# A change to a kernel

A Trainium2 kernel in raw Bass. Each change is traced through the code before it is run; then its result is given, and at the end why.

## The inputs

From the reference program:

~~~python
D_MODEL = 1024
BATCH = 1
SEQ = 256
DEPTH = 1
DEC_BATCH = 8
DEC_SEQ = 4
PAST_LEN = 2048
PAGE_SIZE = 128
D_MIX = D_MODEL
D_RET = D_MIX // 2
D_MOBA = D_MIX - D_RET
RET_HEADS = 4
RET_DK = D_RET // RET_HEADS
RET_DV = D_RET // RET_HEADS
RET_CHUNK = 128
MOBA_HEADS = 8
MOBA_HD = D_MOBA // MOBA_HEADS
MOBA_BLOCK = 256
MOBA_TOPK = 3
MOBA_Q_BLOCK = 64
N_EXPERTS = 32
TOP_K = 4
D_FF = D_MODEL
SWIGLU_LIMIT = 7.0
SWIGLU_ALPHA = 1.702
ROPE_BASE = 10000.0
EPS = 1e-5
D_IN = 4 * D_RET + 3 * D_MOBA
SPLIT_POINTS = (D_RET, 2 * D_RET, 3 * D_RET, 4 * D_RET, 4 * D_RET + D_MOBA, 4 * D_RET + 2 * D_MOBA)
NEG = -1e30
kernel_name = 'hymba_retention_moba_moe_step'
_drawn_inputs = setup_inputs
def setup_inputs(seed: int = 0) -> dict:
    key = jax.random.key(seed)
    ks = jax.random.split(key, 18)
    f32 = jnp.float32
    n_pages = PAST_LEN // PAGE_SIZE
    n_used = DEC_BATCH * n_pages
    n_phys = n_used + n_used // 4
    def nrm(k, shape, s):
        return jax.random.normal(k, shape, f32) * s
    return {
        'x_prompt': nrm(ks[0], (BATCH, SEQ, D_MODEL), 1.0),
        'x_sample': nrm(ks[1], (DEC_BATCH, DEC_SEQ, D_MODEL), 1.0),
        'cache_k': nrm(ks[2], (DEPTH, n_phys, PAGE_SIZE, MOBA_HEADS, MOBA_HD), 1.0),
        'cache_v': nrm(ks[3], (DEPTH, n_phys, PAGE_SIZE, MOBA_HEADS, MOBA_HD), 1.0),
        'state_ret': nrm(ks[4], (DEPTH, DEC_BATCH, RET_HEADS, RET_DK, RET_DV), 0.3),
        'page_table': jax.random.permutation(ks[5], n_phys)[:n_used].reshape(DEC_BATCH, n_pages).astype(jnp.int32),
        'norm1_g': 1.0 + nrm(ks[6], (DEPTH, D_MODEL), 0.02),
        'w_in': nrm(ks[7], (DEPTH, D_MODEL, D_IN), D_MODEL ** -0.5),
        'ret_norm_g': 1.0 + nrm(ks[8], (DEPTH, D_RET), 0.02),
        'w_out': nrm(ks[9], (DEPTH, D_MIX, D_MODEL), D_MIX ** -0.5),
        'norm2_g': 1.0 + nrm(ks[10], (DEPTH, D_MODEL), 0.02),
        'router_w': nrm(ks[11], (DEPTH, D_MODEL, N_EXPERTS), D_MODEL ** -0.5),
        'router_b': nrm(ks[12], (DEPTH, N_EXPERTS), 0.01),
        'w_gate_up': nrm(ks[13], (DEPTH, N_EXPERTS, D_MODEL, 2 * D_FF), D_MODEL ** -0.5),
        'b_gate_up': nrm(ks[14], (DEPTH, N_EXPERTS, 2 * D_FF), 0.01),
        'w_down': nrm(ks[15], (DEPTH, N_EXPERTS, D_FF, D_MODEL), D_FF ** -0.5),
        'b_down': nrm(ks[16], (DEPTH, N_EXPERTS, D_MODEL), 0.01),
        'final_norm_g': 1.0 + nrm(ks[17], (D_MODEL,), 0.02),
    }
def setup_inputs(seed=0):
    import zlib
    import numpy as np
    out = dict(_drawn_inputs(seed))
    spreads = {}
    factors = {'b_gate_up': 8.0, 'b_down': 8.0, 'final_norm_g': 2.853}
    for name, (base, spread) in spreads.items():
        noise = np.random.default_rng([zlib.crc32(name.encode()), seed]).standard_normal(out[name].shape)
        drawn = base * np.exp(spread * noise) if base else spread * noise
        out[name] = __import__('jax').numpy.asarray(drawn.astype(out[name].dtype))
    for name, factor in factors.items():
        out[name] = (out[name] * factor).astype(out[name].dtype)
    return out
~~~

## The kernel

This version passes the check below. Parts that the changes do not touch are left out, as marked.

~~~python
from contextlib import ExitStack
import numpy as np
import concourse.bass as bass
from concourse import mybir
F32 = mybir.dt.float32
I32 = mybir.dt.int32
U32 = mybir.dt.uint32
ALU = mybir.AluOpType
ACT = mybir.ActivationFunctionType
AXX = mybir.AxisListType.X
P = 128
D = 1024
# ... lines 13 to 17 left out
TILES = 3
TOK = LP + NS
COLS = (P, P, NS)
E = 32
# ... lines 22 to 45 left out
def shape_constants():
# ... lines 47 to 89 left out
    valid = np.ones((P, TILES))
    valid[NS:, 2] = 0.0
    put("before8", np.tile(np.tril(np.ones((8, 8)), -1).reshape(1, 64), (P, 1)))
# ... lines 93 to 95 left out
    put("earlier", np.triu(np.ones((P, P)), 1))
    put("ones", np.ones((P, P)))
# ... lines 98 to 126 left out
def build_kernel(nc, t, table, outs):
    with ExitStack() as ctx:
# ... lines 129 to 131 left out
        late_cols = sum(c for _, c in table.values()) - ncols
        WORDS = 53176
        arena = ctx.enter_context(nc.sbuf_tensor("arena", [P, WORDS], F32))
        psum = ctx.enter_context(nc.psum_tensor("psum", [P, 8, 512], F32))
# ... lines 136 to 189 left out
        Q = cur; cur += 3328
# ... lines 191 to 249 left out
        picked = at(Q + 936, TILES, E)
# ... lines 251 to 254 left out
        before = at(Q + 1114, 2, 64)
# ... lines 256 to 266 left out
        iota, earlier, ones = late_const("iota"), late_const("earlier"), late_const("ones")
# ... lines 268 to 310 left out
        wo_full, y_zero, y_ready, y_std, y_rstd, hn_ready = map(sem, (
            "wo_full", "y_zero", "y_ready", "y_std", "y_rstd", "hn_ready"))
        lg_full, d4_ready, e4_ready, gates_ready, rank_full = map(sem, (
            "lg_full", "d4_ready", "e4_ready", "gates_ready", "rank_full"))
# ... lines 315 to 343 left out
        def _(pe):
            A = Ring((0, 1), a_full, a_empty)
            V = Ring((2, 3), d_full, d_empty)
            mm, tr = nc.tensor.matmul, nc.tensor.transpose
# ... lines 348 to 360 left out
            def stay_awake(bank, times):
                for _ in range(times):
                    mm(psum[:, bank, :].rearrange("p (a b) -> p a b", a=4), ident,
                       ident.unsqueeze(1).broadcast_to([P, 4, P]), start=True, stop=True)
            pe.wait_ge(consts_in, 16)
            stay_awake(5, 2)
# ... lines 367 to 372 left out
            for tile in range(2):
                stay_awake(5, 2)
# ... lines 375 to 377 left out
            stay_awake(5, 2)
# ... lines 379 to 382 left out
            def sample_part(b):
# ... lines 384 to 386 left out
                for k in range(KC):
                    for j in range(4):
                        last = mm(psum[NS * j:NS * (j + 1), A.bank(), 0:P],
# ... lines 390 to 392 left out
            def k_unit(u):
# ... lines 394 to 401 left out
                for x in range(4):
                    for c in range(4):
                        last = mm(psum[NS * c:NS * (c + 1), bank, P * (n % 4):P * (n % 4 + 1)],
# ... lines 405 to 407 left out
            def prompt_part(b, tile):
# ... lines 409 to 414 left out
                for k in range(KC):
                    last = mm(psum[:, bank, :], h_t[:, k, tile * P:(tile + 1) * P],
# ... lines 417 to 426 left out
            stay_awake(5, 2)
# ... lines 428 to 444 left out
            for g in range(2):
                for c in range(4):
                    last = mm(psum[NS * c:NS * (c + 1), 5, NS * g:NS * (g + 1)],
# ... lines 448 to 462 left out
            def p_transposes(v):
                g, q = v // 4, v % 4
                pe.wait_ge(probs_ready, g + 1)
                n = transposes(A, [s_raw[:, g, 512 * q + 256 * x + r:512 * q + 256 * (x + 1):2]
                                   for x in range(2) for r in range(2)])
                mark[f"pt{v}"] = (a_full, n)
                return n
            def own_transposes(g):
# ... lines 471 to 474 left out
                for s in range(4):
                    last = mm(psum[NS * s:NS * (s + 1), V.bank(), P:P + 1], ident[:, s::4], sm[:, g, 50:51],
                              start=True, stop=True)
                return V.filled(last)
            def values(v, n_pt, n_own=None):
                g, q = v // 4, v % 4
                pe.wait_ge(a_empty, n_pt)
                if q == 0:
                    pe.wait_ge(s_evac, 8)
                    pe.wait_ge(d_empty, n_own)
                    pe.wait_ge(mvs_ready, 1)
                    for s in range(4):
                        mm(psum[NS * s:NS * (s + 1), 6 + g, :], pt_own[0:NS, g, s::4],
                           mv_s[0:NS, :], start=True, stop=False, skip_group_check=True)
                for x in range(2):
                    n = 2 * v + x
                    pe.wait_ge(v_in[n % 3], 64 * (n // 3 + 1))
                    for r in range(2):
                        for s in range(4):
                            j = 2 * x + r
                            last = mm(psum[NS * s:NS * (s + 1), 6 + g, :],
                                      pt_sb[:, v % 2, j * P + s:(j + 1) * P:4],
                                      v_raw(n)[:, s, 512 * r:512 * (r + 1)], start=False,
                                      stop=q == 3 and j == 3, skip_group_check=True)
                    last.then_inc(v_used, 1)
# ... lines 500 to 508 left out
            pt = p_transposes(0)
            po = own_transposes(0)
            for u in range(6):
                V.wait_empty(pe)
                heads = HEADS0[4 * u:4 * u + 4] if u < 2 else HEADS1[2 * (u - 2):2 * (u - 2) + 2]
                for n, h in enumerate(heads):
                    r = 64 * (h % 2)
                    tile, w = (0, P) if u < 2 else (1, LP)
                    last = mm(psum[:, V.bank(), n * w:(n + 1) * w],
# ... lines 518 to 520 left out
            values(0, pt, po)
            prompt_part(6, 0)
            pt = p_transposes(1)
            values(1, pt)
# ... lines 525 to 528 left out
            pt = p_transposes(2)
            values(2, pt)
# ... lines 531 to 537 left out
            for half, ring in ((0, A), (1, V)):
                ring.wait_empty(pe)
                b = ring.bank()
                for c in range(2):
                    for u in range(2):
# ... lines 543 to 545 left out
                        mm(o[:, 0:P], z[:, 2, 0, 64 * h:64 * (h + 1)], pt_prompt[:, n0, :],
                           start=True, stop=True)
                        mm(o[:, P:LP], z[:, 2, 0, 64 * h:64 * (h + 1)], pt_prompt[:, n1, :],
                           start=True, stop=False)
                        last = mm(o[:, P:LP], z[:, 2, 1, 64 * h:64 * (h + 1)],
# ... lines 551 to 564 left out
            pt = p_transposes(3)
            values(3, pt)
            evacuated(rt)
            sc = []
            for tile in range(3):
# ... lines 570 to 572 left out
                for h in range(RH):
                    last = mm(psum[0:w, V.bank(), h * w:(h + 1) * w], rk_t[:, h, lo:lo + w],
# ... lines 575 to 580 left out
            for tile, ring in ((0, A), (1, V)):
                ring.wait_empty(pe)
                for h in range(RH):
                    last = mm(psum[:, ring.bank(), h * P:(h + 1) * P], k_dec[:, tile, h, :],
# ... lines 585 to 589 left out
            pt = p_transposes(4)
            values(4, pt, po)
            o_transposes(0)
            pt = p_transposes(5)
            def output_part(tile, half, bank, chunks):
                for k in chunks:
                    last = mm(psum[:, bank, :], mix_t[:, k, tile * P:(tile + 1) * P],
# ... lines 597 to 599 left out
            def output_sample(half):
                A.wait_empty(pe)
                for k in range(KC):
                    for j in range(4):
                        last = mm(psum[NS * j:NS * (j + 1), A.bank(), 0:P], mix_t[:, k, LP:TOK],
                                  win[:, (7 + half) % 3, k, j * P:(j + 1) * P],
                                  start=k == 0, stop=k == KC - 1)
                mark[f"w_out_s{half}"] = (a_empty, A.filled(last))
            def retention_output(tile):
                A.wait_empty(pe)
                for h in range(RH):
                    o = psum[:, A.bank(), h * P:(h + 1) * P]
                    last = mm(o, sc_p[:, tile, h, :], z_rv[:, tile, h * P:(h + 1) * P],
                              start=True, stop=tile == 0, skip_group_check=True)
                    if tile == 1:
                        last = mm(o, qd_t[:, h, :], st1[:, h, :], start=False, stop=True,
                                  skip_group_check=True)
                mark["ret_out"] = (a_empty, A.filled(last))
            def sample_retention_output():
                A.wait_empty(pe)
                o = [psum[NS * h:NS * (h + 1), A.bank(), 0:P] for h in range(RH)]
                for h in range(RH):
                    mm(o[h], sc_s[0:NS, h, :], z_rv[0:NS, 2, h * P:(h + 1) * P],
                       start=True, stop=False, skip_group_check=True)
                for s in range(SEQS):
                    for h in range(RH):
                        last = mm(o[h], qdm_flat[:, h, NS * s:NS * (s + 1)], state[:, s, h, :],
                                  start=False, stop=s == SEQS - 1, skip_group_check=True)
                A.filled(last)
            pe.wait_ge(d_empty, sc[2])
            pe.wait_ge(state_in, 16)
            sample_retention_output()
            values(5, pt)
            def sample_state(h):
                pe.wait_ge(vblk_ready, h + 1)
                for half in range(2):
                    V.wait_empty(pe)
                    last = mm(psum[:, V.bank(), :], k_dec[0:NS, 2, h, :],
                              v_blk[0:NS, 4 * half:4 * half + 4, :], start=True, stop=True)
                    V.filled(last)
                mark[f"vblk{h}"] = (V.full, V.n)
            attention, retention = range(4, 8), range(4)
            pe.wait_ge(s_evac, 8)
            evacuated(prompt_mix)
            pe.wait_ge(win_in[1], 16 * 3)
            sample_state(0)
            pt = p_transposes(6)
            values(6, pt)
            sample_state(1)
            output_part(0, 0, 4, attention)
# ... lines 650 to 655 stand in the diff
            pe.wait_ge(o_norm, 1)
# ... lines 657 to 664 stand in the diff
                r = COLS[tile]
                ret_mix.append((ring, transposes(ring, [tmp[0:r, tile, c, :] for c in range(4)], r)))
            mark["ret_mix"] = [(r.full, n) for r, n in ret_mix]
            o_transposes(1)
            def logits(tile):
                w = COLS[tile]
                for k in range(KC):
                    last = mm(psum[0:w, LOGITS[tile], E * tile:E * (tile + 1)], h2_t[:, k, tile * P:tile * P + w],
                              rw[:, k, :], start=k == 0, stop=k == KC - 1)
                return last
            def norm_transposes(tile):
                for ring, k0 in ((A, 0), (V, 4)):
                    transposes(ring, [hn[:, tile, k * P:(k + 1) * P] for k in range(k0, k0 + 4)])
            evacuated(ret_mix[:1])
            output_part(0, 0, 4, retention).then_inc(wo_full, 1)
            output_part(0, 1, 6, retention).then_inc(wo_full, 1)
            pe.wait_ge(a_empty, A.n)
            pe.wait_ge(d_empty, V.n)
            output_sample(0)
            output_sample(1)
            output_part(1, 0, 5, retention).then_inc(wo_full, 1)
            output_part(1, 1, 7, attention)
            output_part(1, 1, 7, retention).then_inc(wo_full, 1)
            mark["w_out"] = (wo_full, 4)
            pe.wait_ge(hn_ready, 1)
            norm_transposes(0)
# ... lines 691 to 708 stand in the diff
                          skip_group_check=True, **flags)
            pe.wait_ge(picked_ready, 2)
            count(0, earlier, 0, start=True, stop=True)
# ... lines 712 to 720 stand in the diff
                    for bank in range(2):
                        cols = slice(512 * bank + 256 * kk + m, 512 * bank + 256 * (kk + 1), 2)
                        o = psum[:, 6 + bank, P * (2 * kk + m):P * (2 * kk + m + 1)]
                        for tile in range(2):
                            mm(o, hn[:, tile, cols], sel[:, tile].rearrange("p a b -> p (a b)"),
                               start=tile == 0, stop=False, skip_group_check=True)
                    for bank in range(2):
                        cols = slice(512 * bank + 256 * kk + m, 512 * bank + 256 * (kk + 1), 2)
                        o = psum[:, 6 + bank, P * (2 * kk + m):P * (2 * kk + m + 1)]
                        rows = slice(NS * bank, NS * (bank + 1))
                        last = mm(o, hn[rows, 2, cols], sel[rows, 2].rearrange("p a b -> p (a b)"),
                                  start=False, stop=True, skip_group_check=True)
                if kk == 1:
                    last.then_inc(xt_full, 1)
            def combine(m, units):
                for u in units:
                    tile, half = u // 2, u % 2
                    if u >= 2:
                        pe.wait_ge(comb_added, m * 5 + (u - 1))
                    if u < 4:
                        last = mm(psum[:, 3 + half, :], sgt[:, P * tile:P * (tile + 1)],
                                  out2[:, 512 * half:512 * (half + 1)], start=True, stop=True)
                    else:
                        for j in range(4):
                            last = mm(psum[NS * j:NS * (j + 1), 3, 0:256], sgt[:, 2 * P:2 * P + NS],
                                      out2[:, 256 * j:256 * (j + 1)], start=True, stop=True)
                    last.then_inc(comb_full, 1)
            def bias(n, e):
                pe.wait_ge(u_read, n * 2 + (e + 1))
                for b, g in ((0, 0), (1, 1), (0, 1), (1, 0)):
                    mm(psum[64 * g:64 * (g + 1), b, :], esel[E * b:E * (b + 1), e, :],
                       bgu[E * b:E * (b + 1), g, :], start=True, stop=False, skip_group_check=True)
            def turn_a(n, e):
                pe.wait_ge(a_ready, n * 2 + (e + 1))
                for m in range(4):
                    last = tr(psum[:, 5, P * m:P * (m + 1)], a_sb[:, m::4], ident)
                last.then_inc(at_full, 1)
            def place_y(m, halves):
                pe.wait_ge(sgt_ready, m + 1)
                pe.wait_ge(comb_added, m * 5)
                for tile, half in halves:
                    mm(psum[:, TAIL_BANKS[tile][half], :], ident, y[:, tile, 512 * half:512 * (half + 1)],
                       start=True, stop=False, skip_group_check=True)
                mm(psum[:, 0, 0:256], ident, y_quarters, start=True, stop=False, skip_group_check=True)
            def combine_last(m):
# ... lines 766 to 769 left out
                def token_tile(tile, half):
                    return mm(psum[:, TAIL_BANKS[tile][half], :], sgt[:, P * tile:P * (tile + 1)],
                              out2[:, 512 * half:512 * (half + 1)], start=False, stop=True,
                              skip_group_check=True)
                for j in range(4):
                    last = mm(psum[NS * j:NS * (j + 1), 0, 0:256], sgt[:, 2 * P:2 * P + NS],
# ... lines 776 to 780 left out
                mm(psum[:, 5, 0:1], same_row, stat[:, 52:53],
# ... lines 782 to 785 left out
            def pair(n, landed, ahead):
# ... lines 787 to 789 left out
                for e in range(2):
                    lhs = slice(SLOTS * e, SLOTS * (e + 1))
                    for kk in range(4):
                        slot, value = landed(PARTS * e + kk)
                        pe.wait_ge(wt_in[slot], value)
                        for m in range(2):
                            for b in range(2):
                                for g in range(2):
                                    c = 1024 * g + 512 * b
                                    last = mm(psum[64 * g:64 * (g + 1), b, :], xt[:, 2 * kk + m, lhs],
# ... lines 800 to 824 left out
                    for q in range(2):
                        slot, value = landed(PARTS * e + 4 + q)
                        pe.wait_ge(wt_in[slot], value)
                        for m in range(4):
                            for g in range(2):
                                last = mm(psum[64 * g:64 * (g + 1), 2, :],
# ... lines 831 to 834 left out
            def last_pair(n, landed):
                pe.wait_ge(xt_ready, n + 1)
                pe.wait_ge(esel_ready, n + 1)
                def gates(e):
                    lhs = slice(SLOTS * e, SLOTS * (e + 1))
                    for kk in range(4):
                        slot, value = landed(4 * e + kk)
                        pe.wait_ge(wt_in[slot], value)
                        for m in range(2):
                            for b in range(2):
                                for g in range(2):
                                    c = 1024 * g + 512 * b
                                    last = mm(psum[64 * g:64 * (g + 1), 6 * e + b, :], xt[:, 2 * kk + m, lhs],
                                              gate_slot[slot][:, m, c:c + 512], start=False,
                                              stop=kk == 3 and m == 1, skip_group_check=True)
                        last.then_inc(w_used, 1)
                def down(e, q):
                    slot, value = landed(8 + 2 * e + q)
                    if e == 1 and q == 1:
                        pe.wait_ge(half_in, 16)
                    else:
                        pe.wait_ge(wt_in[slot], value)
                    a_t = at_last if e else at_sb
                    for m in range(4):
                        if e == 1 and q == 1 and m == 2:
                            pe.wait_ge(wt_in[slot], value)
                        for g in range(2):
                            last = mm(psum[64 * g:64 * (g + 1), 1 if e else 2, :],
                                      a_t[:, m, SLOTS * q:SLOTS * (q + 1)],
                                      down_slot[slot][:, m, 512 * g:512 * (g + 1)],
                                      start=q == 0 and m == 0, stop=q == 1 and m == 3)
                    last.then_inc(w_used, 1)
                bias(n, 0)
                gates(0)
                pe.wait_ge(sgt_ready, n + 1)
                pe.wait_ge(out_ready, n * 2 + 1)
                combine(n, range(2))
                for b, g in ((0, 0), (1, 1), (0, 1), (1, 0)):
                    mm(psum[64 * g:64 * (g + 1), 6 + b, :], esel[E * b:E * (b + 1), 1, :],
                       bgu[E * b:E * (b + 1), g, :], start=True, stop=False, skip_group_check=True)
                turn_a(n, 0)
                combine(n, range(2, 5))
                pe.wait_ge(selg_ready, n + 1)
                pe.wait_ge(u_read, n * 2 + 2)
                for tile in range(3):
                    last = tr(psum[:, 0, P * tile:P * (tile + 1)],
                              selg[:, tile].rearrange("p a b -> p (a b)"), ident)
                last.then_inc(sgt_full, 1)
                gates(1)
                pe.wait_ge(at_ready, n * 2 + 1)
                down(0, 0)
                turn_a(n, 1)
                down(0, 1)
                place_y(n + 1, ((0, 0),))
                pe.wait_ge(at_ready, n * 2 + 2)
                down(1, 0)
                down(1, 1)
            stay_awake(V.bank(), 1)
# ... lines 893 to 901 stand in the diff
            last.then_inc(gt_full, 1)
            stay_awake(4, 2)
            pe.wait_ge(bias_in, 48)
            pe.sem_inc(out_ready, 1)
            pe.sem_inc(sgt_full, 1)
            def in_turn(i, half):
                return lambda part: ((12 * half + part) % RING, i * 48 + 16 * ((12 * half + part) // RING + 1))
            def in_extra(n):
                return lambda part: (part % RING, n * 32 + (16 * (part // RING) - 112)) if part % RING < 4 else \
                    (part, n * 16 + 144)
            with pe.Fori(0, PAIRS // 2 - 1) as i:
                pair(i * 2, in_turn(i, 0), True)
                pair(i * 2 + 1, in_turn(i, 1), True)
            pair(PAIRS - 2, in_turn(PAIRS // 2 - 1, 0), True)
            last_pair(PAIRS - 1, in_turn(PAIRS // 2 - 1, 1))
            more = extra_pairs(pe)
            with pe.If(more > 0):
                pe.wait_ge(out_half, 1)
                pe.wait_ge(y_placed, 3)
                with pe.Fori(PAIRS, more + PAIRS) as n:
                    pe.wait_ge(xt_ready, n)
                    pe.wait_ge(sgt_ready, n + 1)
                    gather(n, 0)
                    gather(n, 1)
                    pair(n, in_extra(n), False)
                place_y(more + PAIRS, ((0, 0), (0, 1), (1, 0), (1, 1)))
            with pe.Else():
                pe.nop()
            combine_last(more + PAIRS)
        @block.scalar
        def _(act):
            A = Ring((0, 1), a_full, a_empty)
            chain = [0]
            def link(ins):
                chain[0] += 1
                ins.then_inc(act_step, 1)
                act.wait_ge(act_step, chain[0])
            def copy(out, in_, scale=1.0):
                return nc.scalar.activation(out, in_, ACT.Copy, scale=scale)
            def evacuate(out, rows=P, width=512):
                A.wait_full(act)
                A.emptied(copy(out, psum[0:rows, A.bank(), 0:width]))
            def evacuate_sample(out):
                A.wait_full(act)
# ... lines 946 to 999 left out
            def evacuate_pt(v):
                if v >= 2:
                    act.wait_ge(v_used, 2 * (v - 1))
                evacuate(pt_sb[:, v % 2, :])
# ... lines 1004 to 1036 left out
            evacuate_scores(5)
            evacuate_sample(z[0:NS, 0, 2, :])
            act.wait_ge(mk_stored, 32)
            evacuate_block(z[:, 1])
            evacuate_scores(6)
            evacuate_block(z[:, 1], 1)
            evacuate_scores(7)
            evacuate_sample(z[0:NS, 1, 2, :])
            evacuate_block(z_rv)
            probabilities(0)
            evacuate_block(z_rv, 1)
            evacuate_sample(z_rv[0:NS, 2, :])
            evacuate_pt(0)
            act.wait_ge(p_bias, 1)
            for b in range(MH):
                ins = nc.scalar.activation(s_prompt[:, b, :], s_prompt[:, b, :], ACT.Exp,
                                           bias=pm[:, 16 + b:17 + b], scale=SCALE,
                                           accum_out=pm[:, 32 + b:33 + b])
            for h in range(MH):
                s = s_prompt[:, 8 + 2 * h:10 + 2 * h, :]
                ins = nc.scalar.activation(s, s, ACT.Exp, bias=pm[:, 24 + h:25 + h], scale=SCALE,
                                           accum_out=pm[:, 40 + h:41 + h])
            ins.then_inc(p_exp, 1)
            evacuate_block(z_rg)
            evacuate_pt(1)
            evacuate_block(z_rg, 1)
            evacuate_sample(z_rg[0:NS, 2, :])
            evacuate_pt(2)
            probabilities(1)
            for u in range(0, 6, 2):
                evacuate(pt_prompt[:, 4 * u:4 * u + 4, :].rearrange("p b t -> p (b t)"))
            A.wait_full(act)
            A.emptied(copy(mix_t[:, 4:6, 0:LP], psum[:, A.bank(), :].rearrange("p (c w) -> p c w", c=2)))
            evacuate_t(rq_t, 0)
            evacuate_t(rq_t, 2)
            evacuate_t(rk_t, 0)
            evacuate(qd_t.rearrange("p h t -> p (h t)"))
            evacuate_pt(3)
            evacuate(st1.rearrange("p h t -> p (h t)"))
            evacuate_pt(4)
            evacuate_pt(5)
            act.wait_ge(qdec_ready, 1)
            act.wait_ge(kdec_ready, 1)
            evacuate_sample(ret_o[0:NS, 2].rearrange("p h d -> p (h d)"))
# ... lines 1081 to 1093 stand in the diff
                act.wait_ge(y_ready, n + 1)
                link(nc.scalar.activation(hn[:, tile, :], y[:, tile, :], ACT.Square,
                                          accum_out=stat[:, 9 + tile:10 + tile]))
                nc.scalar.activation(stat[:, 12 + tile:13 + tile], stat[:, 9 + tile:10 + tile], ACT.Sqrt,
                                     scale=1.0 / D, bias=const("eps")).then_inc(y_std, 1)
            def scaled(n, tile):
                act.wait_ge(y_rstd, n + 1)
                copy(hn[:, tile, :], y[:, tile, :], scale=stat[:, 15 + tile:16 + tile])\
                    .then_inc(hn_ready, 1)
            root(0, 0)
            evacuate_sample(out_s0[0:NS, :])
            evacuate_sample(out_s1[0:NS, :])
            scaled(0, 0)
            root(1, 2)
            scaled(1, 2)
            act.wait_ge(st2_stored, 16)
            root(2, 1)
            evacuate_scaled(h2_t, P, 0, range(4), gain[:, 8:16])
            evacuate_scaled(h2_t, NS, 2, range(KC), gain[:, 8:16])
            evacuate_scaled(h2_t, P, 1, range(4), gain[:, 8:16])
            act.wait_ge(hn_ready, 2)
            copy(hn[NS:2 * NS, 2, :], hn[0:NS, 2, :]).then_inc(hn_copied, 1)
            act.wait_ge(d4_ready, 1)
            nc.scalar.activation(top_w, top_w, ACT.Exp).then_inc(e4_ready, 1)
            def gathered(n):
                act.wait_ge(xt_full, n + 1)
                for k in range(KC):
                    ins = copy(xt[:, k, :], psum[:, 6 + k // 4, P * (k % 4):P * (k % 4 + 1)],
                               scale=gain[:, 20 + 4 * (k % 2) + k // 2:21 + 4 * (k % 2) + k // 2])
                ins.then_inc(xt_ready, 1)
            def pair(n, ahead):
                for e in range(2):
                    act.wait_ge(glu_ready, n * 2 + (e + 1))
                    nc.scalar.activation(sg_sb, g_sb, ACT.Sigmoid, scale=ALPHA).then_inc(sigm_ready, 1)
                    act.wait_ge(at_full, n * 2 + (e + 1))
                    copy(at_sb.rearrange("p q t -> p (q t)"), psum[:, 5, :]).then_inc(at_ready, 1)
                    if e == 0:
                        act.wait_ge(sgt_full, n + 2)
                        copy(sgt, psum[:, 7, 0:TILES * P]).then_inc(sgt_ready, 1)
                    elif ahead:
                        gathered(n + 1)
                    act.wait_ge(w_used, n * 12 + PARTS * (e + 1))
                    for g in range(2):
                        ins = copy(out2[64 * e:64 * (e + 1), 512 * g:512 * (g + 1)],
# ... lines 1138 to 1179 left out
        def _(dve):
# ... lines 1181 to 1447 left out
            v.tensor_scalar(hn[:, 1, :], y[:, 1, :], stat[:, 16:17], None, ALU.mult).then_inc(hn_ready, 1)
# ... lines 1449 to 1460 left out
                v.tensor_tensor(dst, dst, w, ALU.mult).then_inc(selg_ready, 1)
            dve.wait_ge(moe_zero, 1)
            dve.wait_ge(router_in, 32)
            dve.wait_ge(late_in, 16)
            for tile in (0, 2, 1):
                w = COLS[tile]
                dve.wait_ge(lg_full, 2 if tile == 1 else 1)
                link(v.tensor_tensor(lg[0:w, tile, :], psum[0:w, LOGITS[tile], E * tile:E * (tile + 1)], rb[0:w, :],
                                     ALU.add))
                link(v.max(top_v[:, tile, :], lg[:, tile, :]))
                link(v.max_index(top_i[:, tile, :], top_v[:, tile, :], lg[:, tile, :]))
                link(v.tensor_copy(top_f[:, tile, :], top_i[:, tile, 0:4]))
                link(v.tensor_tensor(hot[:, tile], iota[:, 0:E].unsqueeze(1).broadcast_to([P, 4, E]),
                                     top_f[:, tile, :].unsqueeze(2).broadcast_to([P, 4, E]), ALU.is_equal))
                ins = v.reduce_sum(picked[:, tile, :], hot[:, tile].rearrange("p k e -> p e k"), axis=AXX)
                if tile == 2:
                    link(ins)
                    ins = v.tensor_scalar(picked[:, tile, :], picked[:, tile, :],
                                          const("valid")[:, 2:3], None, ALU.mult)
                ins.then_inc(picked_ready, 1)
            v.tensor_tensor(top_w, top_v[:, :, 0:4], top_v[:, :, 0:1].broadcast_to([P, TILES, 4]),
                            ALU.subtract).then_inc(d4_ready, 1)
            dve.wait_ge(picked_ready, 3)
            link(v.tensor_scalar(picked_off, picked, -BIG, BIG, ALU.mult, ALU.add))
            dve.wait_ge(moe_zero, 2)
            dve.wait_ge(rank_full, 1)
            v.tensor_tensor(rankm[:, :, 0:E], psum[:, 5, 0:3 * E].rearrange("p (t e) -> p t e", t=3),
                            picked_off, ALU.add).then_inc(rank_ready, 1)
            slots0 = iota[:, 0:SLOTS]
            dve.wait_ge(rank_ready, 1)
            v.tensor_copy(rankm[NS:2 * NS, 2, 0:E], rankm[0:NS, 2, 0:E]).then_inc(rank_ready, 1)
            dve.wait_ge(rank_ready, 2)
            one_hot(0, slots0, 0, False)
            hot12 = hot.rearrange("p t k e -> p (t k) e")
            hotw12 = hotw.rearrange("p t k e -> p (t k) e")
            valid = const("valid").unsqueeze(2).broadcast_to([P, TILES, E])
            dve.wait_ge(e4_ready, 1)
            link(v.reduce_sum(stat[:, 56:59], top_w, axis=AXX))
            link(v.reciprocal(stat[:, 59:62], stat[:, 56:59]))
            link(v.tensor_tensor(top_w, top_w, stat[:, 59:62].unsqueeze(2).broadcast_to([P, TILES, 4]), ALU.mult))
            link(v.tensor_tensor(hotw12, hot12,
                                 top_w.rearrange("p t k -> p (t k)").unsqueeze(2).broadcast_to([P, 12, E]),
                                 ALU.mult))
# ... lines 1504 to 1510 stand in the diff
                                 iota[:, SLOTS::SLOTS].unsqueeze(2).broadcast_to([P, 4, PAIRS]), ALU.is_gt))
            link(v.reduce_sum(n_over_f, flat, axis=AXX))
            v.tensor_copy(n_over_i, n_over_f).then_inc(over_ready, 1)
            def choose_bias(first):
                v.tensor_copy(esel[0:2 * E], late_const("expert")[0:2 * E, bass.ds(first, 2)].unsqueeze(2)
                              .broadcast_to([2 * E, 2, SLOTS]))\
                    .then_inc(esel_ready, 1)
            def pair(n, ahead, gates_of_both_first=False):
                for e in range(2):
                    m = n * 2 + e
                    dve.wait_ge(w_used, n * 12 + ((4 if gates_of_both_first else PARTS) * e + 4))
                    first_bank = 6 * e if gates_of_both_first else 0
                    u = psum[:, first_bank:first_bank + 2, :].rearrange("p b (f two) -> p b f two", two=2)
                    two = lambda w: w.rearrange("p (b f) -> p b f", b=2)
                    v.tensor_scalar(two(g_sb), u[:, :, :, 0], LIMIT, None, ALU.min).then_inc(glu_ready, 1)
                    v.tensor_scalar(two(l_sb), u[:, :, :, 1], LIMIT, -LIMIT, ALU.min, ALU.max)\
                        .then_inc(u_read, 1)
                    dve.wait_ge(glu_ready, m + 1)
                    dve.wait_ge(u_read, m + 2)
                    v.scalar_tensor_tensor(l_sb, l_sb, 1.0, g_sb, ALU.add, ALU.mult)\
                        .then_inc(lin_ready, 1)
                    dve.wait_ge(lin_ready, m + 1)
                    dve.wait_ge(sigm_ready, m + 1)
                    v.tensor_tensor(a_sb, l_sb, sg_sb, ALU.mult).then_inc(a_ready, 1)
                    if e == 0:
                        added(n)
                    elif ahead:
                        choose_bias(n * 2 + 2)
            def added(n):
                for i in range(5):
                    tile, half = i // 2, i % 2
                    dve.wait_ge(comb_full, n * 5 + (i + 1))
                    if i < 4:
                        dst, got = y[:, tile, 512 * half:512 * (half + 1)], psum[:, 3 + half, :]
                    else:
                        dst, got = y_quarters, psum[:, 3, 0:256]
                    v.tensor_tensor(dst, got, dst, ALU.add).then_inc(comb_added, 1)
            def place_y():
                for tile, half in ((0, 1), (1, 0), (1, 1)):
                    v.tensor_copy(psum[:, TAIL_BANKS[tile][half], :], y[:, tile, 512 * half:512 * (half + 1)])\
                        .then_inc(y_placed, 1)
            dve.wait_ge(y_ready, 2)
            for j in range(4):
# ... lines 1554 to 1628 left out
        def _(pool):
# ... lines 1630 to 1635 left out
            link(g_.memset(stat, 0.0))
            pool.sem_inc(zeroed, 1)
            link(g_.memset(z[:, :, 2, :], 0.0))
            pool.sem_inc(zeroed, 1)
            g_.memset(qk.rearrange("p a b c -> p (a b c)"), 0.0).then_inc(qk_zero, 1)
            g_.memset(q_own.rearrange("p a b c -> p (a b c)"), 0.0).then_inc(qk_zero, 1)
            pool.wait_ge(k_rows_ready, 1)
            for u in range(K_UNITS):
                if u >= 4:
                    pool.wait_ge(k_trans, u - 3)
                pool.indirect_dma_start(out=k_raw[:, u % 4, :], out_offset=None, in_=ck,
                                        in_offset=bass.IndirectOffsetOnAxis(ap=k_rows[:, u:u + 1], axis=0),
                                        bounds_check=n_phys * 32 - 1).then_inc(k_in[u % 4], 16)
            def v_set(n):
                if n < 2:
                    pool.wait_ge(k_trans, K_UNITS - 2 + 2 * n)
                elif n > 2:
                    pool.wait_ge(v_used, n - 2)
                if n == 8:
                    pool.wait_ge(*mark["block6"])
                for s in range(4):
                    row = v_rows[:, 4 * (n // 8) + s, n % 8:n % 8 + 1]
                    pool.indirect_dma_start(out=v_raw(n)[:, s, :], out_offset=None, in_=cv,
                                            in_offset=bass.IndirectOffsetOnAxis(ap=row, axis=0),
                                            bounds_check=n_phys * 64 - 1).then_inc(v_in[n % 3], 16)
            def v_block(h):
                if h:
                    pool.wait_ge(*mark[f"vblk{h - 1}"])
                g_.tensor_tensor(v_blk[0:NS],
                                 z_rv[0:NS, 2, h * P:(h + 1) * P].unsqueeze(1).broadcast_to([NS, SEQS, P]),
                                 const("seq_mask")[0:NS].unsqueeze(2).broadcast_to([NS, SEQS, P]),
                                 ALU.mult).then_inc(vblk_ready, 1)
            pool.wait_ge(v_rows_ready, 1)
            for n in range(8):
                v_set(n)
            pool.wait_ge(*mark["block6"])
            link(g_.memset(qdm_flat.rearrange("p a b -> p (a b)"), 0.0))
            pool.sem_inc(qdm_zero, 1)
            for n in range(8, 12):
                v_set(n)
            pool.wait_ge(tables_in, 16)
            pool.wait_ge(*mark["pt3"])
            wait_all(pool, mark["z5"])
            pool.wait_ge(*mark["sc"])
# ... lines 1680 to 1687 stand in the diff
            pool.wait_ge(st2_ready, 1)
            pool.dma_start(outs[4][0, 0].rearrange("h k v -> k h v"), st2).then_inc(st2_stored, 16)
            pool.wait_ge(state_new, 1)
            pool.dma_start(outs[7][0].rearrange("s h k v -> k (s h) v"),
                           state.rearrange("p s h v -> p (s h) v")).then_inc(state_stored, 16)
            pool.wait_ge(*mark["pt7"])
            link(g_.memset(y[:, 2, :], 0.0))
            pool.sem_inc(y_zero, 1)
            wait_all(pool, mark["ret_mix"])
            link(g_.memset(lg.rearrange("p a b -> p (a b)"), 0.0))
            link(g_.memset(out2, 0.0))
            pool.sem_inc(moe_zero, 1)
            pool.wait_ge(*mark["w_out"])
            g_.memset(sgt, 0.0)
            g_.memset(rankm.rearrange("p a b -> p (a b)"), BIG)
            link(g_.memset(gates.rearrange("p a b -> p (a b)"), 0.0))
            pool.sem_inc(moe_zero, 1)
        @block.sync
        def _(sp):
            head = table["lane"][0] + 2
            sp.dma_start(consts[:, 0:head], t["shape_consts"][:, 0:head]).then_inc(consts_in, 16)
            sp.dma_start(x_sb[0:NS, 2, :], x_s).then_inc(x_in[2], 16)
            sp.dma_start(x_sb[:, 0, :], x_p[:, 0, :]).then_inc(x_in[0], 16)
            sp.dma_start(gain_in[0:8, :], t["norm1_g"][0].rearrange("(k p) -> k p", p=P)).then_inc(gains_in, 16)
            sp.dma_start(gain_in[8:16, :], t["norm2_g"][0].rearrange("(k p) -> k p", p=P)).then_inc(gains_in, 16)
            sp.dma_start(gain_in[16:20, :], t["ret_norm_g"][0].rearrange("(k p) -> k p", p=P)).then_inc(gains_in, 16)
            sp.dma_start(gain2_in[0:4, :], t["norm2_g"][0].rearrange("(k c) -> k c", k=4)).then_inc(gains_in, 16)
            sp.dma_start(page_all, t["page_table"].rearrange("s n -> (s n)").partition_broadcast(P)).then_inc(pages_in, 16)
            sp.dma_start(x_sb[:, 1, :], x_p[:, 1, :]).then_inc(x_in[1], 16)
            def load_block(b):
                if b >= 3:
                    sp.wait_ge(*mark[f"block{b - 3}"])
                src = w_in[:, :, 512 * BLOCKS[b]:512 * (BLOCKS[b] + 1)] if b < 7 else \
                    w_out[:, :, 512 * (b - 7):512 * (b - 6)]
                sp.dma_start(win[:, b % 3], src).then_inc(win_in[b % 3], 16)
            def store(prompt, sampled, slot, done):
                sp.dma_start(prompt[0, 0].rearrange("(t p) h d -> p t (h d)", p=P),
                             z[:, slot, 0:2, :]).then_inc(done, 16)
                sp.dma_start(sampled[0].rearrange("s i h d -> (s i) (h d)"),
                             z[0:NS, slot, 2, :]).then_inc(done, 16)
            load_block(0)
            load_block(1)
            sp.dma_start(consts[:, head:], t["shape_consts"][:, head:ncols]).then_inc(tables_in, 16)
# ... lines 1731 to 1844 left out
~~~

## The check

Each version is built for the chip and then run in the instruction-level simulator with its race detector on. The run must end, and the outputs must be finite and agree with the reference within bounds. A version can fail by a data race, a semaphore race, a deadlock, NaN or inf, wrong values, a read of memory that it has not written, or a refusal by the build. The simulator fills memory that was never written with NaN and refuses most reads of bytes that still belong to an earlier tile.

## Change 1, to the kernel above

~~~diff
--- before.py
+++ after.py
@@ -650,6 +650,8 @@
             pe.wait_ge(a_empty, n_st1)
             retention_output(0)
             retention_output(1)
+            pt = p_transposes(7)
+            values(7, pt)
             pe.wait_ge(own_ready, 1)
             output_part(1, 0, 5, attention)
             sample_state(2)
@@ -657,8 +659,6 @@
             pe.wait_ge(win_in[2], 16 * 3)
             output_part(0, 1, 6, attention)
             sample_state(3)
-            pt = p_transposes(7)
-            values(7, pt)
             pe.wait_ge(ret_ready, 1)
             ret_mix = []
             for tile, ring in ((0, A), (1, V), (2, A)):
@@ -691,18 +691,19 @@
             n_0 = (A.n, V.n)
             pe.wait_ge(hn_ready, 2)
             n_2 = transposes(A, [hn[0:NS, 2, k * P:(k + 1) * P] for k in range(KC)], NS)
+            stay_awake(7, 2)
+            pe.wait_ge(hn_ready, 3)
+            norm_transposes(1)
             pe.wait_ge(a_empty, n_0[0])
             pe.wait_ge(d_empty, n_0[1])
             pe.wait_ge(router_in, 32)
             logits(0)
-            pe.wait_ge(hn_ready, 3)
-            norm_transposes(1)
             pe.wait_ge(a_empty, n_2)
             logits(2).then_inc(lg_full, 1)
-            stay_awake(7, 1)
             pe.wait_ge(a_empty, A.n)
             pe.wait_ge(d_empty, V.n)
             logits(1).then_inc(lg_full, 1)
+            stay_awake(7, 1)
             pe.wait_ge(late_in, 16)
             def count(tile, lhs, src, **flags):
                 return mm(psum[:, 5, E * tile:E * (tile + 1)], lhs, picked[:, src, :],
@@ -712,9 +713,13 @@
             count(1, ones, 0, start=False, stop=False)
             count(2, ones, 0, start=False, stop=False)
             count(2, earlier, 2, start=False, stop=False)
+            stay_awake(7, 1)
             pe.wait_ge(picked_ready, 3)
             count(1, earlier, 1, start=False, stop=True)
             count(2, ones, 1, start=False, stop=True).then_inc(rank_full, 1)
+            for tile in range(TILES):
+                last = mm(psum[:, 0, 0:E], ones, picked[:, tile, :], start=tile == 0, stop=tile == TILES - 1)
+            last.then_inc(rank_full, 1)
             def gather(n, kk):
                 pe.wait_ge(sel_ready, n + 1)
                 for m in range(2):
@@ -893,9 +898,6 @@
             pe.wait_ge(hn_copied, 1)
             gather(0, 0)
             gather(0, 1)
-            for tile in range(TILES):
-                last = count(3, ones, tile, start=tile == 0, stop=tile == TILES - 1)
-            last.then_inc(rank_full, 1)
             pe.wait_ge(gates_ready, 1)
             for tile in range(3):
                 last = tr(psum[0:E, 2, P * tile:P * (tile + 1)], gates[:, tile, 0:E], ident)
@@ -1081,13 +1083,13 @@
             evacuate_pt(6)
             evacuate(ret_o[:, 0].rearrange("p h d -> p (h d)"))
             evacuate(ret_o[:, 1].rearrange("p h d -> p (h d)"))
+            evacuate_pt(7)
             wait_all(act, mark["z6"])
             nc.scalar.activation(sig_g, z_rg.rearrange("p t (h d) -> p t h d", h=RH),
                                  ACT.Sigmoid).then_inc(sig_ready, 1)
             act.wait_ge(var_ready, 1)
             nc.scalar.activation(stat[:, 36:48], stat[:, 24:36], ACT.Sqrt, scale=1.0 / P,
                                  bias=const("eps")).then_inc(std_ready, 1)
-            evacuate_pt(7)
             evacuate_scaled(mix_t, P, 0, range(4), gain[:, 16:20])
             evacuate_scaled(mix_t, NS, 2, range(4), gain[:, 16:20])
             def root(n, tile):
@@ -1504,7 +1506,7 @@
             link(v.reduce_sum(gates[:, :, 0:E], hotw.rearrange("p t k e -> p t e k"), axis=AXX))
             v.tensor_tensor(gates[:, :, 0:E], gates[:, :, 0:E], valid, ALU.mult).then_inc(gates_ready, 1)
             dve.wait_ge(rank_full, 2)
-            tot = psum[:, 5, 3 * E:4 * E].rearrange("p (n e) -> p n e", e=2)
+            tot = psum[:, 0, 0:E].rearrange("p (n e) -> p n e", e=2)
             link(v.reduce_max(pair_n, tot, axis=AXX))
             flat = flag.rearrange("p r n -> p (r n)")
             link(v.tensor_tensor(flag, pair_n.unsqueeze(1).broadcast_to([P, 4, PAIRS]),
@@ -1680,8 +1682,8 @@
             v_block(0)
             v_set(12)
             v_set(13)
+            v_set(14)
             v_block(1)
-            v_set(14)
             v_set(15)
             v_block(2)
             v_block(3)
~~~

### Trace

1. Hunks in order.
   - PE: `p_transposes(7)`/`values(7)` move ahead of `own_ready` (ring A, bank 7, `v_used`).
   - PE: the old copy after `sample_state(3)` goes.
   - PE: `stay_awake(7, 2)` is added after the tile 2 transposes, `norm_transposes(1)` moves before `logits(0)`, and `stay_awake(7, 1)` moves behind `logits(1)`.
   - PE: another `stay_awake(7, 1)` is added, and expert totals go to `psum[:, 0, 0:E]` with the second `rank_full` increment.
   - PE: the totals in bank 5, columns 96:128, are removed.
   - ACT: `evacuate_pt(7)` moves behind the two `ret_o` evacuations.
   - DVE: `tot` reads bank 0.
   - Pool: `v_set(14)` precedes `v_block(1)`.

2. Does ring A keep one order on both sides? PE fills pt6, `retention_output(0)`, `retention_output(1)`, pt7, then the ret_mix tiles. ACT empties `evacuate_pt(6)`, `ret_o[:, 0]`, `ret_o[:, 1]`, `evacuate_pt(7)`, then `evacuate_scaled(mix_t, P, 0...)`. The sequences match. `evacuate_pt(7)` waits `v_used` ≥ 12, which is met after `values(5)`, the last reader of `pt_sb[:, 1]`.

3. Can the earlier `values(7)` hang with Pool? It needs n=14 in slot 2 at 64*5=320 and n=15 in slot 0 at 64*6=384. `v_set(14)` waits `v_used` ≥ 12 (`values(5)`), which also proves that n=11, the slot's former tenant, was consumed. `v_block(1)` waits vblk0, filled by `sample_state(0)`. `v_set(15)` waits 13, the first increment of `values(6)`. All these PE events precede `values(7)`. `sample_state(1)` needs `vblk_ready` 2; `v_set(14)` ahead of that block needs only 12, already reached. `v_block(2)` follows `v_set(15)` and needs `sample_state(1)`. No cycle appears.

4. Bank 7 receives group 1 of `values`; `output_part(1, 1, 7, ...)` still comes after `o_transposes(1)`. Pool's "pt7" wait names the same event, only earlier, still behind `state_new`. ACT's `z6` and `var_ready` waits now follow pt7's evacuation, and that evacuation needs neither.

5. Logits order: do the ring waits still suffice? `norm_transposes(1)` fills the next A and V entries after tile 0 and tile 2, under the ring's own empty waits. `logits(0)` keeps the `n_0` waits, `logits(2)` keeps `n_2`, `logits(1)` keeps `A.n` and `V.n`. The first `lg_full` increment was already behind `norm_transposes(1)`, so DVE's loop loses no early signal.

6. Is bank 7 free at the new `stay_awake(7, 2)`? Bank 7 holds tile 1's second output half, which DVE adds into y. The PE has only waited `hn_ready` ≥ 2, that is ACT's `scaled(1, 2)`, itself behind `y_rstd` 2 from DVE. Tile 1's sum is certified by `y_ready` 3 and then by `hn_ready` 3, waited after the dummy matmuls. The access is ordered if DVE reads bank 7 before issuing the second `y_rstd`, and races otherwise. Those DVE lines are left out, so this stays open. DVE has ACT's Square and Sqrt of tile 2 to wait out there, room for tile 1's sum.

7. Do the later dummies hit `LOGITS[1]`? Its value is left out. `count(0, ...)` writes bank 5 after `picked_ready` 2 only, while tile 1's logits may be under read, so it should not be 5. The old dummy ran beside reads of tiles 0 and 2, so those are not 7. Whether `LOGITS[1]` is 7 cannot be read here.

8. Totals in bank 0: who used it last? Ring A, and `pe.wait_ge(a_empty, A.n)` before `logits(1)` clears that. The three matmuls start at tile 0 and stop at tile 2; `picked_ready` ≥ 3 covers all of `picked`, tile 2 already masked. All 128×32 values are written, and `"p (n e) -> p n e", e=2` gives 16 pairs.

9. `rank_full` may reach 2 before DVE passes its wait for 1. Both increments come from PE matmuls, which the Trainium skill on TensorE says complete in program order, so 1 still means the counts landed. DVE then reads bank 5 while PE writes bank 0, separate banks.

10. Is bank 0 overwritten before `tot` is read? Printed intermediate writes go to 6, 7, 2, 4 and a V bank. The next writer is `bias`, whose operand `esel` comes from `choose_bias`, issued by DVE after the linked `reduce_max`. `last_pair` shows the `esel_ready` wait; the first pair's wait lines are left out.

11. The moves and totals hold. Riskiest is `stay_awake(7, 2)` against DVE's read of bank 7, closed only through `pe.wait_ge(hn_ready, 2)` and an unseen DVE order; should it fail, a data race is met first. No printed line shows a fault, so a pass is forecast.

Verdict before the run: it passes the check (chance of passing: 66 in 100).

### Result

The version failed with a data race.

~~~text
PsumBankConflict: PSUM bank conflict (core 0): DVE READ(psum) and the earlier PE WRITE(psum) both use PSUM bank 7, partitions 0-31, and nothing orders them: the earlier instruction is PE instruction #1401 and engine DVE is only synchronized with PE instructions through #1383.
Prior Instruction I-1691 :  PE Matmult out=[dt.float32@psum_set+3584:[[4096, 128], [1, 512]]] in=[dt.float32@arena_set+32768:[[53176, 128], [0, 4], [1, 128]], dt.float32@arena_set+32768:[[53176, 128], [1, 128]]] start_tensor_calc=True stop_tensor_calc=True tile_size=(128, 128) tile_position=(0, 0) 
Current Instruction I-3637 : DVE TensorTensor wait:S[wo_full]>=4 out=[dt.float32@arena_set+43906:[[53176, 128], [1, 512]]] in=[dt.float32@psum_set+3584:[[4096, 128], [1, 512]], dt.float32@arena_set+43906:[[53176, 128], [1, 512]]] op=AluOpType.add  update:S[y_ready]++1
~~~

## Trying a fix

Step 6 found it: PE #1401 is a `stay_awake(7, 2)` matmul, I-3637 the DVE add behind `wo_full` 4; DVE knows PE only through #1383. The dummies need a bank already read: `hn_ready` 1 follows ACT's Square of all of `y[:, 0, :]`, so tile 0's bank 4 serves.

~~~diff
--- before.py
+++ after.py
@@ -692,5 +692,5 @@
             pe.wait_ge(hn_ready, 2)
             n_2 = transposes(A, [hn[0:NS, 2, k * P:(k + 1) * P] for k in range(KC)], NS)
-            stay_awake(7, 2)
+            stay_awake(4, 2)
             pe.wait_ge(hn_ready, 3)
             norm_transposes(1)
~~~

Bank 4's tile 0 sum lies behind `y_ready` 1, `y_rstd` 1 and `hn_ready` 1, which PE has waited for, and no logits have been issued yet. Any logits placed in bank 4 later follow in queue order and start their own group. The remaining risk is the two later `stay_awake(7, 1)` calls: they race if the unprinted `LOGITS[1]` is 7. That the change picked bank 7 there makes this unlikely, so a pass is expected. Chance of passing: 80 in 100.

The patched version passed the check.

The run confirms that bank 4 is ordered where bank 7 was not, and the race detector finds nothing further; the patched version was not run on a chip. The DVE line that reads bank 4 is left out: the try inferred from ACT's read of all of `y[:, 0, :]` that this read comes before `y_ready` 1, and the run bears that out. The patch cures the fault and gives up nothing: both dummy matmuls stand in the same place. The forecast's doubt about `LOGITS[1]` rested on a left-out line; both later `stay_awake(7, 1)` calls passed in this run. No other printed place needs mending.

## Why change 1 failed

The rule, from the message, is that two engines that use the same partitions of one PSUM bank need an ordering. Before the change no dummy stood between the tile 2 transposes and `pe.wait_ge(hn_ready, 3)`; the only printed one on bank 7 came after that wait, which covers tile 1's sum.

The kernel would be at fault on a chip too: the Trainium skill's PSUM page says that a TensorE write at the same time as a VectorE read of one bank × quadrant raises `PSUM_COLLISION`, and that colliding reads mostly get wrong data. With the write simply first, `start=True` destroys the sum before it is read.

The trace in hindsight. Step 6 had the exact pair: "The access is ordered if DVE reads bank 7 before issuing the second `y_rstd`, and races otherwise." It then offered "room for tile 1's sum" from ACT's running time, which is no ordering, and step 11 counted the open question towards a pass.

The printed lines pointed the other way. `root(1, 2)` and `scaled(1, 2)` put tile 2 second, `root(2, 1)` waits for the third `y_ready`, and tile 1's own signal is the third `hn_ready`. The step noted that third wait but did not compare the old dummy's position, behind it, with that of the added one, ahead of it.

The later dummies on bank 7 that step 7 left open stand behind `hn_ready` 3, and the patched version keeps them.

To carry over. When a matmul, a dummy one included, is placed ahead of a semaphore wait, check which tile each count of that semaphore certifies, and take its bank as free only if the earlier accesses by other engines to the quadrants it writes are ordered before it by waits already passed; time to spare on another engine orders nothing.
